# One hybrid streaming convolution encoder layer with final RMS norm

A Trainium2 kernel in Tile, and a series of changes to it. Each change is traced through the code, then its result is given.

Activations are held channel-major: eight `X` tiles of 128 channels by 576 tokens (512 prompt, 64 sample) stay in SBUF for the whole kernel. `Stream` brings weight chunks in by DMA and splits each into a rounded `hi` part and a `lo` remainder, and `mm` forms each product from three matmuls into a `mm` tile of PSUM. The RMS scale is applied when a product leaves PSUM, so `xg` holds unnormalised, gain-scaled pairs, and `Sum` collects squares that a matmul with `ones` adds across partitions. Two feed-forward blocks enclose the gated convolutions, of which the 31-tap one runs its taps on VectorE at background priority; `finish2` makes its last output tiles in two token halves, so that the first half can be normalised and stored early. Semaphores are generated from tile accesses, and each pool tag hands out its slots in the order of the tiles' first writes.

## The reference

~~~python
import jax, jax.numpy as jnp
from jax import lax
import numpy as np
D_MODEL = 1024
BATCH = 1
SEQ = 512
DEPTH = 1
DEC_BATCH = 1
DEC_SEQ = 64
PAST_LEN = 512
CHUNK = 64
D_A = D_MODEL
D_B = D_MODEL
CONV_A_WIDTH = 3
CONV_B_WIDTH = 31
D_FF = 2816
D_IN = 3 * D_A + 2 * D_B + 2 * D_MODEL
EPS = 1e-6
kernel_name = "hybrid_streaming_conv_encoder_step"
def rms_norm(x, g):
    xf = x.astype(jnp.float32)
    y = xf * lax.rsqrt(jnp.mean(xf * xf, axis=-1, keepdims=True) + EPS)
    return (y * g.astype(jnp.float32)).astype(x.dtype)
def layer_norm(x, g, b):
    xf = x.astype(jnp.float32)
    mu = jnp.mean(xf, axis=-1, keepdims=True)
    var = jnp.mean(jnp.square(xf - mu), axis=-1, keepdims=True)
    y = (xf - mu) * lax.rsqrt(var + EPS)
    return (y * g.astype(jnp.float32) + b.astype(jnp.float32)).astype(x.dtype)
def swiglu_ffn(x, w_gate_up, w_down):
    gate, up = jnp.split(x @ w_gate_up, 2, axis=-1)
    return (jax.nn.silu(gate) * up) @ w_down
def causal_depthwise_conv(x, hist, w):
    width = w.shape[0]
    xp = jnp.concatenate([hist.astype(x.dtype), x], axis=1)
    y = lax.conv_general_dilated(
        xp, w[:, None, :].astype(x.dtype), window_strides=(1,), padding="VALID",
        dimension_numbers=("NWC", "WIO", "NWC"), feature_group_count=x.shape[-1])
    new_hist = xp[:, xp.shape[1] - (width - 1):]
    return y, new_hist
def encoder_layer(x, hist_a, hist_b, ffn1_norm, ffn1_w_gate_up, ffn1_w_down, mix_norm, w_in,
                  conv_a_w, conv_b_w, conv_b_bias, conv_b_ln_g, conv_b_ln_b,
                  w_a_out, w_b_out, w_out, ffn2_norm, ffn2_w_gate_up, ffn2_w_down):
    x = x + 0.5 * swiglu_ffn(rms_norm(x, ffn1_norm), ffn1_w_gate_up, ffn1_w_down)
    h = rms_norm(x, mix_norm)
    p = h @ w_in
    cuts = [D_A, 2 * D_A, 3 * D_A, 3 * D_A + 2 * D_B, 3 * D_A + 2 * D_B + D_MODEL]
    a_b, a_c, a_v, b_u, gate_a, gate_b = jnp.split(p, cuts, axis=-1)
    a_conv, new_a = causal_depthwise_conv(a_c * a_v, hist_a, conv_a_w)
    y_a = (a_b * a_conv) @ w_a_out
    glu = b_u[..., :D_B] * jax.nn.sigmoid(b_u[..., D_B:])
    b_conv, new_b = causal_depthwise_conv(glu, hist_b, conv_b_w)
    b_act = jax.nn.silu(layer_norm(b_conv + conv_b_bias, conv_b_ln_g, conv_b_ln_b))
    y_b = b_act @ w_b_out
    merged = jax.nn.sigmoid(gate_a) * y_a + jax.nn.sigmoid(gate_b) * y_b
    x = x + merged @ w_out
    x = x + 0.5 * swiglu_ffn(rms_norm(x, ffn2_norm), ffn2_w_gate_up, ffn2_w_down)
    return x, new_a, new_b
def setup_inputs(seed: int = 0) -> dict:
    key = jax.random.key(seed)
    k = jax.random.split(key, 24)
    f32 = jnp.float32
    def nrm(kk, shape, scale):
        return jax.random.normal(kk, shape, f32) * scale
    def gain(kk, shape):
        return 1.0 + 0.02 * jax.random.normal(kk, shape, f32)
    L = DEPTH
    return {
        "x_prompt": nrm(k[0], (BATCH, SEQ, D_MODEL), 1.0),
        "x_sample": nrm(k[1], (DEC_BATCH, DEC_SEQ, D_MODEL), 1.0),
        "cache_conv_a": nrm(k[2], (L, DEC_BATCH, CONV_A_WIDTH - 1, D_A), 1.0),
        "cache_conv_b": nrm(k[3], (L, DEC_BATCH, CONV_B_WIDTH - 1, D_B), 1.0),
        "ffn1_norm": gain(k[4], (L, D_MODEL)),
        "ffn1_w_gate_up": nrm(k[5], (L, D_MODEL, 2 * D_FF), D_MODEL ** -0.5),
        "ffn1_w_down": nrm(k[6], (L, D_FF, D_MODEL), D_FF ** -0.5),
        "mix_norm": gain(k[7], (L, D_MODEL)),
        "w_in": nrm(k[8], (L, D_MODEL, D_IN), D_MODEL ** -0.5),
        "conv_a_w": nrm(k[9], (L, CONV_A_WIDTH, D_A), CONV_A_WIDTH ** -0.5),
        "conv_b_w": nrm(k[10], (L, CONV_B_WIDTH, D_B), CONV_B_WIDTH ** -0.5),
        "conv_b_bias": nrm(k[11], (L, D_B), 0.02),
        "conv_b_ln_g": gain(k[12], (L, D_B)),
        "conv_b_ln_b": nrm(k[13], (L, D_B), 0.02),
        "w_a_out": nrm(k[14], (L, D_A, D_MODEL), D_A ** -0.5),
        "w_b_out": nrm(k[15], (L, D_B, D_MODEL), D_B ** -0.5),
        "w_out": nrm(k[16], (L, D_MODEL, D_MODEL), D_MODEL ** -0.5),
        "ffn2_norm": gain(k[17], (L, D_MODEL)),
        "ffn2_w_gate_up": nrm(k[18], (L, D_MODEL, 2 * D_FF), D_MODEL ** -0.5),
        "ffn2_w_down": nrm(k[19], (L, D_FF, D_MODEL), D_FF ** -0.5),
        "final_norm": gain(k[20], (D_MODEL,)),
    }
def reference(x_prompt, x_sample, cache_conv_a, cache_conv_b, ffn1_norm, ffn1_w_gate_up,
              ffn1_w_down, mix_norm, w_in, conv_a_w, conv_b_w, conv_b_bias, conv_b_ln_g,
              conv_b_ln_b, w_a_out, w_b_out, w_out, ffn2_norm, ffn2_w_gate_up, ffn2_w_down,
              final_norm):
    xp, xs = x_prompt, x_sample
    pa, pb, sa, sb = [], [], [], []
    for l in range(DEPTH):
        w = (ffn1_norm[l], ffn1_w_gate_up[l], ffn1_w_down[l], mix_norm[l], w_in[l],
             conv_a_w[l], conv_b_w[l], conv_b_bias[l], conv_b_ln_g[l], conv_b_ln_b[l],
             w_a_out[l], w_b_out[l], w_out[l], ffn2_norm[l], ffn2_w_gate_up[l], ffn2_w_down[l])
        zero_a = jnp.zeros((xp.shape[0], CONV_A_WIDTH - 1, D_A), xp.dtype)
        zero_b = jnp.zeros((xp.shape[0], CONV_B_WIDTH - 1, D_B), xp.dtype)
        xp, hpa, hpb = encoder_layer(xp, zero_a, zero_b, *w)
        xs, hsa, hsb = encoder_layer(xs, cache_conv_a[l], cache_conv_b[l], *w)
        pa.append(hpa); pb.append(hpb); sa.append(hsa); sb.append(hsb)
    y_prompt = rms_norm(xp, final_norm)
    y_sample = rms_norm(xs, final_norm)
    new_conv_a_prompt = jnp.stack(pa, axis=0)
    new_conv_b_prompt = jnp.stack(pb, axis=0)
    new_conv_a_sample = jnp.stack(sa, axis=0)
    new_conv_b_sample = jnp.stack(sb, axis=0)
    return (y_prompt, y_sample, new_conv_a_prompt, new_conv_b_prompt, new_conv_a_sample, new_conv_b_sample)
_drawn_inputs = setup_inputs
def setup_inputs(seed=0):
    import zlib
    import numpy as np
    out = dict(_drawn_inputs(seed))
    spreads = {}
    factors = {'ffn1_norm': 4.79,
     'conv_b_bias': 5.01,
     'conv_b_ln_g': 46.387,
     'conv_b_ln_b': 45.075,
     'ffn2_norm': 8.0,
     'final_norm': 8.704,
     'cache_conv_a': 5.662}
    for name, (base, spread) in spreads.items():
        noise = np.random.default_rng([zlib.crc32(name.encode()), seed]).standard_normal(out[name].shape)
        drawn = base * np.exp(spread * noise) if base else spread * noise
        out[name] = __import__('jax').numpy.asarray(drawn.astype(out[name].dtype))
    for name, factor in factors.items():
        out[name] = (out[name] * factor).astype(out[name].dtype)
    return out
~~~

## The kernel

This version passes the check below.

~~~python
from contextlib import ExitStack, contextmanager
import concourse.bass as bass
import concourse.tile as tile
from concourse import mybir
from concourse._compat import with_exitstack
F32 = mybir.dt.float32
F32R = mybir.dt.float32r
I32 = mybir.dt.int32
AF = mybir.ActivationFunctionType
ALU = mybir.AluOpType
P = 128
D = 1024
KT = D // P
DFF = 2816
FT = DFF // P
SEQ = 512
DSEQ = 64
T = SEQ + DSEQ
H = T // 2
EPS = 1e-6
WA, WB = 3, 31
HA, HB = WA - 1, WB - 1
LA = HA + SEQ + HA + DSEQ
LB = HB + SEQ + HB + DSEQ
R_N1, R_NM, R_N2, R_NF = 0, 1, 2, 3
R_CA = 4
R_CB = R_CA + WA
R_BIAS = R_CB + WB
R_LG, R_LB = R_BIAS + 1, R_BIAS + 2
R_HA = R_LB + 1
R_HB = R_HA + HA
NPAR = R_HB + HB
NHIST = 2 * HB + 2 * HA
GROUPS = (range(0, FT // 2), range(FT // 2, FT))
LATE = range(4, KT)
@with_exitstack
def tile_encoder_step(
    ctx: ExitStack,
    tc: tile.TileContext,
    x, params, ffn1_gu, ffn1_dn, w_in, w_a_out, w_b_out, w_out, ffn2_gu, ffn2_dn,
    y, hist,
):
    nc = tc.nc
    cpool = ctx.enter_context(tc.tile_pool(name="cpool", bufs=1))
    wraw = ctx.enter_context(tc.tile_pool(name="wraw", bufs=3))
    wsp = ctx.enter_context(tc.tile_pool(name="wsp", bufs=3))
    act = ctx.enter_context(tc.tile_pool(name="act", bufs=49))
    tmp = ctx.enter_context(tc.tile_pool(name="tmp", bufs=3))
    rpool = ctx.enter_context(tc.tile_pool(name="rpool", bufs=1))
    mmps = ctx.enter_context(tc.tile_pool(name="mmps", bufs=3, space=bass.MemoryType.PSUM))
    auxps = ctx.enter_context(tc.tile_pool(name="auxps", bufs=2, space=bass.MemoryType.PSUM))
    uid = [0]
    def nm(s):
        uid[0] += 1
        return f"{s}_{uid[0]}"
    def atile(dt=F32, n=T):
        return act.tile([P, LB], dt, tag="act", name=nm("act"))[:, :n]
    def ttile():
        return tmp.tile([P, T], F32, tag="tmp", name=nm("tmp"))
    def psum2():
        return mmps.tile([P, 2, 512], F32, tag="mm", name=nm("mm"))
    def halves(ap):
        return ap.rearrange("p (s n) -> p s n", s=2)
    def half(ap, s):
        return ap[:, s * H : (s + 1) * H]
    @contextmanager
    def background():
        at = tc.cur_priority
        tc.cur_priority = at + 1_000_000
        yield
        tc.cur_priority = at
    ones = cpool.tile([P, P], F32, tag="ones", name="ones")
    nc.gpsimd.memset(ones, 1.0)
    prm = cpool.tile([P, KT, NPAR], F32, tag="prm", name="prm")
    nc.scalar.dma_start(prm, params.rearrange("p (j r) -> p j r", j=KT))
    hst = cpool.tile([P, KT, NHIST], F32, tag="hst", name="hst")
    X = [cpool.tile([P, T], F32, tag=f"x{j}", name=f"x{j}") for j in range(KT)]
    def par(j, r, n=1):
        return prm[:, j, r : r + n]
    class Stream:
        def __init__(self, ahead):
            self.src, self.ready, self.ahead, self.done = [], {}, ahead, 0
        def add(self, w, row0, k, col0, eng="dve", kept=False):
            ap = w[0, row0 : row0 + k * P, col0 : col0 + P].rearrange("(k p) n -> p k n", p=P)
            self.src.append((ap, k, eng, kept))
            return len(self.src) - 1
        def prep(self):
            n = self.done
            self.done += 1
            ap, k, eng, kept = self.src[n]
            raw = wraw.tile([P, KT, P], F32, tag="raw", name=nm("raw"))[:, :k, :]
            nc.sync.dma_start(raw, ap)
            if kept:
                hi, lo = (atile(F32R, k * P).rearrange("p (k n) -> p k n", n=P) for _ in range(2))
            else:
                hi, lo = (
                    wsp.tile([P, KT, P], F32R, tag=t, name=nm(t))[:, :k, :] for t in ("whi", "wlo")
                )
            nc.scalar.copy(hi, raw)
            e = nc.gpsimd if eng == "pool" else nc.vector
            e.tensor_tensor(lo, raw, hi.bitcast(F32), op=ALU.subtract)
            self.ready[n] = (hi, lo)
        def get(self, n):
            while self.done < min(len(self.src), n + 1 + self.ahead):
                self.prep()
            return self.ready.pop(n)
    ws = Stream(2)
    plan = {}
    def plan_tile(name, w, row0, ks, col0, **how):
        plan[name] = []
        for k in ks:
            plan[name].append(ws.add(w, row0, k, col0, **how))
            row0 += k * P
    FIRST = [("f1", "g", 0), ("f1", "u", 0), ("f1", "g", 1)]
    def gu_col(part, i):
        return i * P + (DFF if part == "u" else 0)
    def plan_ffn(f, gu, dn):
        for g, grp in enumerate(GROUPS):
            for i in grp:
                for part in "gu":
                    if (f, part, i) not in plan:
                        plan_tile((f, part, i), gu, 0, (KT,), gu_col(part, i))
            for j in range(KT):
                kept = f == "f2" and g == 1 and j in LATE
                plan_tile(
                    (f, "d", g, j), dn, grp[0] * P, (4, 4, 3) if kept else (6, 5), j * P, kept=kept
                )
    for name in FIRST:
        plan[name] = []
    for c in range(2):
        for name in FIRST:
            plan[name].append(ws.add(ffn1_gu, c * 4 * P, 4, gu_col(*name[1:]), kept=True))
    plan_ffn("f1", ffn1_gu, ffn1_dn)
    for j in range(KT):
        for b in (4, 3):
            plan_tile(("p", b, j), w_in, 0, (KT,), b * D + j * P)
    for j in range(KT):
        for b in (1, 2, 0):
            plan_tile(("p", b, j), w_in, 0, (KT,), b * D + j * P, eng="pool")
    for j in range(KT):
        plan_tile(("p", 5, j), w_in, 0, (KT,), 5 * D + j * P, eng="pool")
        plan_tile(("ya", j), w_a_out, 0, (KT,), j * P, eng="pool")
    for j in range(KT):
        plan_tile(("p", 6, j), w_in, 0, (KT,), 6 * D + j * P, eng="pool")
    for j in range(KT):
        plan_tile(("yb", j), w_b_out, 0, (KT,), j * P)
    for j in range(KT):
        plan_tile(("o", j), w_out, 0, (KT,), j * P)
    plan_ffn("f2", ffn2_gu, ffn2_dn)
    def mm(ps, w, kk, xs, first, last, parts=(0, 1)):
        (whi, wlo), (xh, xl) = w, xs
        for n, (a, b) in enumerate(((whi, xh), (whi, xl), (wlo, xh))):
            for s in parts:
                nc.tensor.matmul(
                    ps[:, s, :H], a[:, kk, :], half(b, s),
                    start=first and n == 0, stop=last and n == 2,
                )
    def chunks(name):
        got = []
        for n in plan[name]:
            w = ws.get(n)
            got += [(w, kk) for kk in range(ws.src[n][1])]
        return got
    early = {}
    def product(name, xs):
        if name in early:
            return early.pop(name)[:, :, :H]
        ps = psum2()
        k = 0
        for n in plan[name]:
            w = ws.get(n)
            for kk in range(ws.src[n][1]):
                mm(ps, w, kk, xs[k], k == 0, k == len(xs) - 1)
                k += 1
        return ps[:, :, :H]
    def split(v):
        hi, lo = atile(F32R), atile(F32R)
        nc.scalar.copy(hi, v)
        nc.vector.tensor_tensor(lo, v, hi.bitcast(F32), op=ALU.subtract)
        return hi, lo
    def split_scaled(v, g):
        hi, lo = atile(F32R), atile(F32R)
        nc.scalar.activation(hi, v, AF.Copy, scale=g)
        nc.vector.scalar_tensor_tensor(lo, v, g, hi.bitcast(F32), op0=ALU.mult, op1=ALU.subtract)
        return hi, lo
    class Sum:
        def __init__(self):
            self.acc = rpool.tile([P, T], F32, tag="acc", name=nm("acc"), bufs=2)
            self.n, self.last = 0, None
        def out(self):
            self.n += 1
            if self.n == 1:
                return self.acc
            self.last = ttile()
            return self.last
        def add(self, e):
            if 1 < self.n < KT:
                e.tensor_tensor(self.acc, self.acc, self.last, op=ALU.add)
        def square(self, v, e=None):
            nc.scalar.activation(self.out(), v, AF.Square)
            self.add(e or nc.gpsimd)
        def total(self, s):
            p = auxps.tile([P, 512], F32, tag="aux", name=nm("aux"))[:, :H]
            nc.tensor.matmul(p, ones, half(self.acc, s), start=True, stop=False)
            nc.tensor.matmul(p, ones, half(self.last, s), start=False, stop=True)
            return p
    def rsqrt(out, a, scr):
        nc.vector.tensor_scalar(
            out.bitcast(I32), a.bitcast(I32), -0.5, 1597463007.0, op0=ALU.mult, op1=ALU.add
        )
        for _ in range(3):
            nc.vector.scalar_tensor_tensor(scr, out, -0.5, out, op0=ALU.mult, op1=ALU.mult)
            nc.vector.tensor_tensor(scr, scr, a, op=ALU.mult)
            nc.vector.scalar_tensor_tensor(out, scr, 1.5, out, op0=ALU.add, op1=ALU.mult)
    def rstd(total, parts=(0, 1)):
        a = rpool.tile([P, T], F32, tag="ra", name=nm("ra"))
        r = rpool.tile([P, T], F32, tag="r", name=nm("r"), bufs=2)
        for s in parts:
            nc.vector.tensor_scalar(
                half(a, s), total.total(s), 1.0 / D, EPS, op0=ALU.mult, op1=ALU.add
            )
        span = slice(parts[0] * H, (parts[-1] + 1) * H)
        rsqrt(r[:, span], a[:, span], ttile()[:, span])
        return r
    ss = Sum()
    xg = []
    for j in range(KT):
        nc.sync.dma_start(X[j], x[j * P : (j + 1) * P, :])
        if j < 2 * len(FIRST):
            ws.prep()
        xg.append(split_scaled(X[j], par(j, R_N1)))
    for j in range(KT):
        ss.square(X[j])
    first = {name: psum2() for name in FIRST}
    firstw = {name: [ws.ready.pop(n) for n in plan[name]] for name in FIRST}
    for k in range(KT):
        for name in FIRST:
            mm(first[name], firstw[name][k // 4], k % 4, xg[k], k == 0, k == KT - 1)
    early.update(first)
    def update(j, ps):
        nc.vector.scalar_tensor_tensor(halves(X[j]), ps, 0.5, halves(X[j]), op0=ALU.mult, op1=ALU.add)
    def ffn(f, xg, sums, finish):
        R = None
        for g, grp in enumerate(GROUPS):
            hs = []
            for i in grp:
                t = ttile()
                ps = product((f, "g", i), xg)
                if R is None:
                    R = rstd(sums)
                nc.vector.tensor_tensor(halves(t), ps, halves(R), op=ALU.mult)
                nc.scalar.activation(t, t, AF.Silu)
                nc.gpsimd.tensor_tensor(t, t, R, op=ALU.mult)
                ps = product((f, "u", i), xg)
                nc.vector.tensor_tensor(halves(t), ps, halves(t), op=ALU.mult)
                hs.append(split(t))
            if g == 0:
                for j in range(KT):
                    update(j, product((f, "d", g, j), hs))
            else:
                finish(hs)
    def finish1(hs):
        for j in range(KT):
            update(j, product(("f1", "d", 1, j), hs))
            nxg.append(split_scaled(X[j], par(j, R_NM)))
            nss.square(X[j])
    nss, nxg = Sum(), []
    ffn("f1", xg, ss, finish1)
    ss, xg = nss, nxg
    def gated(name, xs, t, dst, h):
        ps = product(name, xs)
        for d0, s, n0, n in ((h, 0, 0, H), (h + H, 1, 0, SEQ - H), (2 * h + SEQ, 1, SEQ - H, DSEQ)):
            nc.vector.tensor_tensor(
                dst[:, d0 : d0 + n], ps[:, s, n0 : n0 + n], t[:, s * H + n0 : s * H + n0 + n],
                op=ALU.mult,
            )
    def history(dst, h, j, r_h, col):
        nc.gpsimd.memset(dst[:, :h], 0.0)
        nc.gpsimd.tensor_copy(dst[:, h + SEQ : 2 * h + SEQ], par(j, r_h, h))
    def keep_history(src, h, length, j, col):
        nc.gpsimd.tensor_copy(hst[:, j, col : col + h], src[:, SEQ : SEQ + h])
        nc.gpsimd.tensor_copy(hst[:, j, col + h : col + 2 * h], src[:, length - h : length])
    lnsum = Sum()
    R = None
    C = []
    for j in range(KT):
        t = ttile()
        ps = product(("p", 4, j), xg)
        if R is None:
            R = rstd(ss)
        nc.vector.tensor_tensor(halves(t), ps, halves(R), op=ALU.mult)
        nc.scalar.activation(t, t, AF.Sigmoid)
        nc.gpsimd.tensor_tensor(t, t, R, op=ALU.mult)
        G = atile(F32, LB)
        history(G, HB, j, R_HB, 0)
        gated(("p", 3, j), xg, t, G, HB)
        keep_history(G, HB, LB, j, 0)
        with background():
            N = LB - HB
            w = atile(F32, N)
            nc.vector.tensor_scalar(
                w, G[:, 0:N], par(j, R_CB), par(j, R_BIAS), op0=ALU.mult, op1=ALU.add
            )
            for k in range(1, WB - 1):
                nc.vector.scalar_tensor_tensor(
                    w, G[:, k : k + N], par(j, R_CB + k), w, op0=ALU.mult, op1=ALU.add
                )
            k = WB - 1
            c = atile()
            for o, i, n in ((0, 0, SEQ), (SEQ, HB + SEQ, DSEQ)):
                nc.vector.scalar_tensor_tensor(
                    c[:, o : o + n], G[:, i + k : i + k + n], par(j, R_CB + k), w[:, i : i + n],
                    op0=ALU.mult, op1=ALU.add,
                )
            nc.gpsimd.tensor_copy(lnsum.out(), c)
            lnsum.add(nc.gpsimd)
        C.append(c)
    AB = []
    for j in range(KT):
        t = ttile()
        ps = product(("p", 1, j), xg)
        nc.vector.tensor_tensor(halves(t), ps, halves(R), op=ALU.mult)
        nc.gpsimd.tensor_tensor(t, t, R, op=ALU.mult)
        G = atile(F32, LA)
        history(G, HA, j, R_HA, 2 * HB)
        gated(("p", 2, j), xg, t, G, HA)
        keep_history(G, HA, LA, j, 2 * HB)
        N = LA - HA
        w = atile(F32, N)
        nc.scalar.activation(w, G[:, 0:N], AF.Copy, scale=par(j, R_CA))
        for k in range(1, WA):
            nc.vector.scalar_tensor_tensor(
                w, G[:, k : k + N], par(j, R_CA + k), w, op0=ALU.mult, op1=ALU.add
            )
        a = ttile()
        for o, i, n in ((0, 0, SEQ), (SEQ, HA + SEQ, DSEQ)):
            nc.gpsimd.tensor_tensor(a[:, o : o + n], w[:, i : i + n], R[:, o : o + n], op=ALU.mult)
        ps = product(("p", 0, j), xg)
        nc.vector.tensor_tensor(halves(a), ps, halves(a), op=ALU.mult)
        AB.append(split(a))
    nc.scalar.dma_start(hist.rearrange("(j p) n -> p j n", p=P), hst)
    M = []
    for j in range(KT):
        t = ttile()
        ps = product(("p", 5, j), xg)
        nc.vector.tensor_tensor(halves(t), ps, halves(R), op=ALU.mult)
        nc.scalar.activation(t, t, AF.Sigmoid)
        ps = product(("ya", j), AB)
        m = atile()
        nc.vector.tensor_tensor(halves(m), ps, halves(t), op=ALU.mult)
        M.append(m)
    SGB = []
    for j in range(KT):
        sg = atile()
        ps = product(("p", 6, j), xg)
        nc.vector.tensor_tensor(halves(sg), ps, halves(R), op=ALU.mult)
        nc.scalar.activation(sg, sg, AF.Sigmoid)
        SGB.append(sg)
    mu = rpool.tile([P, T], F32, tag="ra", name="mu")
    for s in range(2):
        nc.scalar.mul(half(mu, s), lnsum.total(s), 1.0 / D)
    var = Sum()
    for j in range(KT):
        nc.vector.tensor_tensor(C[j], C[j], mu, op=ALU.subtract)
        var.square(C[j], nc.vector if j % 2 else nc.gpsimd)
    RL = rstd(var)
    BA = []
    for j in range(KT):
        nc.vector.tensor_tensor(C[j], C[j], RL, op=ALU.mult)
        t = ttile()
        nc.scalar.activation(t, C[j], AF.Sigmoid, scale=par(j, R_LG), bias=par(j, R_LB))
        nc.vector.tensor_scalar(C[j], C[j], par(j, R_LG), par(j, R_LB), op0=ALU.mult, op1=ALU.add)
        nc.vector.tensor_tensor(t, t, C[j], op=ALU.mult)
        BA.append(split(t))
    MS = []
    for j in range(KT):
        ps = product(("yb", j), BA)
        nc.vector.tensor_tensor(halves(SGB[j]), ps, halves(SGB[j]), op=ALU.mult)
        nc.vector.tensor_tensor(M[j], M[j], SGB[j], op=ALU.add)
        MS.append(split(M[j]))
    ss = Sum()
    xg = []
    for j in range(KT):
        ps = product(("o", j), MS)
        nc.vector.tensor_tensor(halves(X[j]), ps, halves(X[j]), op=ALU.add)
        xg.append(split_scaled(X[j], par(j, R_N2)))
        ss.square(X[j])
    def finish2(hs):
        fsum = Sum()
        for j in range(LATE[0]):
            update(j, product(("f2", "d", 1, j), hs))
            fsum.square(X[j])
        late = {}
        ydst = y.rearrange("(q a p) t -> q p a t", a=2, p=P)
        for s in range(2):
            fsum.n = LATE[0]
            for j in LATE:
                if s == 0:
                    late[j] = chunks(("f2", "d", 1, j))
                ps = psum2()
                for k, (w, kk) in enumerate(late[j]):
                    mm(ps, w, kk, hs[k], k == 0, k == len(hs) - 1, parts=(s,))
                xj = half(X[j], s)
                nc.vector.scalar_tensor_tensor(xj, ps[:, s, :H], 0.5, xj, op0=ALU.mult, op1=ALU.add)
                sq = half(fsum.out(), s)
                nc.scalar.activation(sq, xj, AF.Square)
                if j < KT - 1:
                    nc.gpsimd.tensor_tensor(half(fsum.acc, s), half(fsum.acc, s), sq, op=ALU.add)
            ys = []
            for q in range(KT // 2):
                yt = atile()
                for a in range(2):
                    nc.scalar.activation(
                        half(yt, a), half(X[2 * q + a], s), AF.Copy, scale=par(2 * q + a, R_NF)
                    )
                ys.append(yt)
            RF = half(rstd(fsum, (s,)), s)
            for q, yt in enumerate(ys):
                e = nc.gpsimd if q == 1 else nc.vector
                for a in range(2):
                    e.tensor_tensor(half(yt, a), half(yt, a), RF, op=ALU.mult)
                d = nc.scalar if q % 2 else nc.sync
                d.dma_start(ydst[q, :, :, s * H : (s + 1) * H], halves(yt))
    ffn("f2", xg, ss, finish2)
_WEIGHTS = [
    'ffn1_w_gate_up', 'ffn1_w_down', 'w_in', 'w_a_out', 'w_b_out', 'w_out', 'ffn2_w_gate_up',
    'ffn2_w_down',
]
def kernel(**inputs):
    import numpy as _np
    import concourse.bacc as _bacc
    import concourse.tile as _tile
    from concourse import mybir as _mybir
    from concourse.bass_utils import run_bass_kernel_spmd as _run
    def rows(name):
        return _np.asarray(inputs[name]).reshape(-1, D)
    x = _np.ascontiguousarray(_np.concatenate([rows('x_prompt'), rows('x_sample')]).T)
    params = _np.concatenate([rows(n) for n in (
        'ffn1_norm', 'mix_norm', 'ffn2_norm', 'final_norm', 'conv_a_w', 'conv_b_w', 'conv_b_bias',
        'conv_b_ln_g', 'conv_b_ln_b', 'cache_conv_a', 'cache_conv_b')])
    params = _np.ascontiguousarray(
        params.reshape(NPAR, KT, P).transpose(2, 1, 0)).reshape(P, KT * NPAR)
    nc = _bacc.Bacc("TRN2", target_bir_lowering=False, num_devices=1)
    arrays, args = {}, []
    given = {'x': x, 'params': params}
    given.update((n, _np.ascontiguousarray(inputs[n])) for n in _WEIGHTS)
    for name, a in given.items():
        arrays[f"in_{name}_dram"] = a
        args.append(nc.dram_tensor(f"in_{name}_dram", a.shape, _mybir.dt.from_np(a.dtype), kind="ExternalInput").ap())
    for name, shape in (("y", (D, T)), ("hist", (D, NHIST))):
        args.append(nc.dram_tensor(f"out_{name}_dram", shape, F32, kind="ExternalOutput").ap())
    with _tile.TileContext(nc) as tc:
        tile_encoder_step(tc, *args)
    r = _run(nc, [arrays], core_ids=[0]).results[0]
    y = _np.ascontiguousarray(r["out_y_dram"].T)
    hist = _np.ascontiguousarray(r["out_hist_dram"].T)[None, None]
    b, a = 2 * HB, 2 * HB + HA
    return (
        y[None, :SEQ], y[None, SEQ:],
        hist[:, :, b:a], hist[:, :, :HB], hist[:, :, a:], hist[:, :, HB:b],
    )
~~~

## The check

Each version is built for the chip and then run in the instruction-level simulator with its race detector on. The run must end, and the outputs must be finite and agree with the reference within bounds. A version can fail by a data race (a PSUM bank conflict among them), a semaphore race, a deadlock, NaN or inf, wrong values, a read of memory that it has not written, or a refusal by the build. The simulator fills memory that was never written with NaN and refuses most reads of bytes that still belong to an earlier tile. Tile gives a tile its slot at its first write; tiles of one tag take their slots in the order in which the code first writes them, while other ready work may be reordered; a deadlock over slots is found when the kernel is built.

## Change 1, to the kernel above

~~~diff
--- before.py
+++ after.py
@@ -44,7 +44,8 @@
     cpool = ctx.enter_context(tc.tile_pool(name="cpool", bufs=1))
     wraw = ctx.enter_context(tc.tile_pool(name="wraw", bufs=3))
     wsp = ctx.enter_context(tc.tile_pool(name="wsp", bufs=3))
-    act = ctx.enter_context(tc.tile_pool(name="act", bufs=49))
+    act = ctx.enter_context(tc.tile_pool(name="act", bufs=38))
+    conv = ctx.enter_context(tc.tile_pool(name="conv", bufs=KT))
     tmp = ctx.enter_context(tc.tile_pool(name="tmp", bufs=3))
     rpool = ctx.enter_context(tc.tile_pool(name="rpool", bufs=1))
     mmps = ctx.enter_context(tc.tile_pool(name="mmps", bufs=3, space=bass.MemoryType.PSUM))
~~~

The change cuts `act` from 49 slots to 38 and opens a pool `conv` of `KT` slots, from which no tile is taken. Two things are to be checked: whether 38 slots of `act` hold `xg`, `C`, `AB` and `M` while all are still needed, and whether 38 slots hold `hs` and the kept weight chunks through both passes of `finish2`.

`xg` holds 16 tiles, read last by the `("p", 6, j)` products. `C` holds 8 until the `BA` loop. Each turn of the `AB` loop keeps a pair from `split(a)` until `("ya", 7)`. After turn 6, `act` holds 16 + 8 + 14 = 38 tiles, every slot. Turn 7 needs `G`, first written by `nc.gpsimd.memset(dst[:, :h], 0.0)`, and this write waits.

Without `G`, `("p", 2, 7)` cannot drain. Without `a`, `("p", 0, 7)` cannot drain, and the next `t`, queued behind `a` in `tmp`, cannot drain `("p", 5, 0)`. These hold all three `mm` slots, so `("ya", 0)` cannot start, and behind it lie `("ya", 7)` and the `("p", 6, j)` products that release `AB` and `xg`. `C` leaves through later `tmp` tiles. The circle is closed.

In `finish2`, `hs` takes 22 slots, leaving eight pairs for `LATE`'s twelve; they end inside `j = 6`, before any second-pass product may open. That second fault lies later in the code, so the memset stops first.

Verdict: it deadlocks.

Result: the version deadlocked.

~~~text
DeadlockException: Deadlock detected!
Tile act_663_6825 (needed by I-6826, InstMemset from kernel.py::279) is waiting for a slot of tag 'act' of pool 'act' (bufs=38); all of that tag's slots are held by act_351_3547, act_352_3548, act_360_3632, act_361_3633, act_370_3719, act_371_3720, act_380_3806, act_381_3807, act_390_3893, act_391_3894, act_400_3980, act_401_3981, act_410_4067, act_411_4068, act_420_4154, act_421_4155, act_440_4335, act_452_4492, act_465_4651, act_478_4810, act_491_4969, act_504_5128, act_517_5287, act_530_5446, act_548_5635, act_549_5636, act_566_5823, act_567_5824, act_584_6011, act_585_6012, act_602_6199, a [cut]
Tile mm_681_7014 (needed by I-7021, InstMatmult from kernel.py::155) is waiting for a slot of tag 'mm' of pool 'mmps' (bufs=3); all of that tag's slots are held by mm_664_6828, mm_670_6895, mm_677_6957.
[cut]
~~~

## Change 2, to the kernel above

~~~diff
--- before.py
+++ after.py
@@ -389,7 +389,7 @@
         fsum = Sum()
         for j in range(LATE[0]):
             update(j, product(("f2", "d", 1, j), hs))
-            fsum.square(X[j])
+            fsum.square(X[j], nc.gpsimd)
         late = {}
         ydst = y.rearrange("(q a p) t -> q p a t", a=2, p=P)
         for s in range(2):
@@ -439,7 +439,7 @@
         'ffn1_norm', 'mix_norm', 'ffn2_norm', 'final_norm', 'conv_a_w', 'conv_b_w', 'conv_b_bias',
         'conv_b_ln_g', 'conv_b_ln_b', 'cache_conv_a', 'cache_conv_b')])
     params = _np.ascontiguousarray(
-        params.reshape(NPAR, KT, P).transpose(2, 1, 0)).reshape(P, KT * NPAR)
+        params.reshape(NPAR, KT, P).transpose(2, 0, 1)).reshape(P, NPAR * KT)
     nc = _bacc.Bacc("TRN2", target_bir_lowering=False, num_devices=1)
     arrays, args = {}, []
     given = {'x': x, 'params': params}
~~~

The change passes `nc.gpsimd` explicitly to `fsum.square` in `finish2` and makes the host lay out `params` with the parameter row ahead of the channel tile. Two things are to be checked: whether the additions into `fsum.acc` keep their engine and order, and whether the host's column order of `params` matches the `(j r)` view loaded into `prm` and read by `par`.

`square` ends with `self.add(e or nc.gpsimd)`. The old call passed no engine, so `e` was `None` and GpSimd did the addition. The new call passes `nc.gpsimd`, which selects the same engine for the same instructions in the same order. The sum in `fsum.acc` is unchanged.

The host now transposes to (partition, row, tile), so row `r` of channel tile `j` lands in column `r * 8 + j`. The load still reads `params.rearrange("p (j r) -> p j r", j=KT)`, so `prm[:, j, r]` is column `j * 73 + r`. Both layouts have 584 columns, so every shape agrees and the build has nothing to refuse.

For `par(1, R_N1)` the column is 73 = 9 * 8 + 1, which is row 9, the third tap of `conv_b_w`, in place of `ffn1_norm`. `par(0, R_NM)` is column 1, which is `ffn1_norm` of the next channel tile. Norm gains, taps, biases and cached histories are all mixed up, so `y` and `hist` are computed from wrong parameters.

Verdict: it gives wrong values.

Result: the version gave wrong values.

~~~text
output 0 (1, 512, 1024): relative error 1.020e+00 (under 2e-2 is asked for); farthest at (0, 360, 20): -7.864773750305176 for 35.50053787231445
output 1 (1, 64, 1024): relative error 1.020e+00 (under 2e-2 is asked for); farthest at (0, 1, 2): 12.637479782104492 for -26.78407859802246
output 2 (1, 1, 2, 1024): relative error 4.264e+00 (under 2e-2 is asked for); farthest at (0, 0, 0, 836): 31.346738815307617 for 0.1189156174659729
output 3 (1, 1, 30, 1024): relative error 2.113e+00 (under 2e-2 is asked for); farthest at (0, 0, 16, 288): -5.596245765686035 for 1.06105375289917
output 4 (1, 1, 2, 1024): relative error 3.197e+00 (under 2e-2 is asked for); farthest at (0, 0, 1, 575): -20.912052154541016 for 0.013833324424922466
[cut]
~~~

## Change 3, to the kernel above

~~~diff
--- before.py
+++ after.py
@@ -44,8 +44,9 @@
     cpool = ctx.enter_context(tc.tile_pool(name="cpool", bufs=1))
     wraw = ctx.enter_context(tc.tile_pool(name="wraw", bufs=3))
     wsp = ctx.enter_context(tc.tile_pool(name="wsp", bufs=3))
-    act = ctx.enter_context(tc.tile_pool(name="act", bufs=49))
-    tmp = ctx.enter_context(tc.tile_pool(name="tmp", bufs=3))
+    act = ctx.enter_context(tc.tile_pool(name="act", bufs=42))
+    conv = ctx.enter_context(tc.tile_pool(name="conv", bufs=KT))
+    tmp = ctx.enter_context(tc.tile_pool(name="tmp", bufs=4))
     rpool = ctx.enter_context(tc.tile_pool(name="rpool", bufs=1))
     mmps = ctx.enter_context(tc.tile_pool(name="mmps", bufs=3, space=bass.MemoryType.PSUM))
     auxps = ctx.enter_context(tc.tile_pool(name="auxps", bufs=2, space=bass.MemoryType.PSUM))
~~~

The change cuts `act` from 49 slots to 42, raises `tmp` from 3 to 4, and opens a pool `conv` from which no tile is taken. Two things are to be checked: whether 42 slots of `act` hold `xg`, `C`, `AB` and the growing `M` together, and whether 42 slots hold `hs` and the kept chunks in `late` until the second pass of `finish2`.

`xg` holds 16 tiles until the `("p", 6, j)` products, `C` holds 8 until the `BA` loop, and `AB` holds 16 until `("ya", 7)`, since every `ya` product reads all of them. That is 40 of 42 slots. `M[0]` and `M[1]` take the last two. The first write of `M[2]`, `nc.vector.tensor_tensor(halves(m), ps, halves(t), op=ALU.mult)`, waits.

The result of `("ya", 2)` therefore stays in `mm`. `("p", 5, 3)` and `("p", 5, 4)` drain into `t`, but `("ya", 3)` and `("ya", 4)` stay, because `M[3]` and `M[4]` queue behind `M[2]`. All three `mm` slots are held, so `("p", 5, 5)` cannot start, and `("ya", 7)`, which would release `AB`, lies behind it. The `t` of turn 5 is never written, so the later `tmp` tiles through which `BA` releases `C` wait too. Nothing returns a slot.

In `finish2`, 42 - 22 = 20 slots take ten kept pairs. The tenth opens `j = 7`, after which the second pass can run `j = 4` and release six slots. That place holds, but the `M` loop comes first and stops.

Verdict: it deadlocks.

Result: the version deadlocked.

~~~text
DeadlockException: Deadlock detected!
Tile act_705_7299 (needed by I-7300, InstTensorTensor from kernel.py::351) is waiting for a slot of tag 'act' of pool 'act' (bufs=42); all of that tag's slots are held by act_351_3547, act_352_3548, act_360_3632, act_361_3633, act_370_3719, act_371_3720, act_380_3806, act_381_3807, act_390_3893, act_391_3894, act_400_3980, act_401_3981, act_410_4067, act_411_4068, act_420_4154, act_421_4155, act_440_4335, act_452_4492, act_465_4651, act_478_4810, act_491_4969, act_504_5128, act_517_5287, act_530_5446, act_548_5635, act_549_5636, act_566_5823, act_567_5824, act_584_6011, act_585_6012, act_602_6 [cut]
Tile mm_727_7532 (needed by I-7539, InstMatmult from kernel.py::155) is waiting for a slot of tag 'mm' of pool 'mmps' (bufs=3); all of that tag's slots are held by mm_701_7244, mm_711_7359, mm_721_7474.
[cut]
~~~

## Change 4, to the kernel above

~~~diff
--- before.py
+++ after.py
@@ -44,7 +44,8 @@
     cpool = ctx.enter_context(tc.tile_pool(name="cpool", bufs=1))
     wraw = ctx.enter_context(tc.tile_pool(name="wraw", bufs=3))
     wsp = ctx.enter_context(tc.tile_pool(name="wsp", bufs=3))
-    act = ctx.enter_context(tc.tile_pool(name="act", bufs=49))
+    act = ctx.enter_context(tc.tile_pool(name="act", bufs=38))
+    conv = ctx.enter_context(tc.tile_pool(name="conv", bufs=KT))
     tmp = ctx.enter_context(tc.tile_pool(name="tmp", bufs=3))
     rpool = ctx.enter_context(tc.tile_pool(name="rpool", bufs=1))
     mmps = ctx.enter_context(tc.tile_pool(name="mmps", bufs=3, space=bass.MemoryType.PSUM))
@@ -55,6 +56,8 @@
         return f"{s}_{uid[0]}"
     def atile(dt=F32, n=T):
         return act.tile([P, LB], dt, tag="act", name=nm("act"))[:, :n]
+    def ctile():
+        return conv.tile([P, T], F32, tag="c", name=nm("c"))
     def ttile():
         return tmp.tile([P, T], F32, tag="tmp", name=nm("tmp"))
     def psum2():
@@ -199,6 +202,14 @@
         def square(self, v, e=None):
             nc.scalar.activation(self.out(), v, AF.Square)
             self.add(e or nc.gpsimd)
+        def plain(self, v):
+            self.n += 1
+            if self.n == 1:
+                nc.gpsimd.tensor_copy(self.acc, v)
+            elif self.n < KT:
+                nc.gpsimd.tensor_tensor(self.acc, self.acc, v, op=ALU.add)
+            else:
+                self.last = v
         def total(self, s):
             p = auxps.tile([P, 512], F32, tag="aux", name=nm("aux"))[:, :H]
             nc.tensor.matmul(p, ones, half(self.acc, s), start=True, stop=False)
@@ -297,23 +308,23 @@
         keep_history(G, HB, LB, j, 0)
         with background():
             N = LB - HB
-            w = atile(F32, N)
-            nc.vector.tensor_scalar(
-                w, G[:, 0:N], par(j, R_CB), par(j, R_BIAS), op0=ALU.mult, op1=ALU.add
-            )
-            for k in range(1, WB - 1):
-                nc.vector.scalar_tensor_tensor(
-                    w, G[:, k : k + N], par(j, R_CB + k), w, op0=ALU.mult, op1=ALU.add
+            w = [
+                conv.tile([P, LB], F32, tag="w", name=nm("w"), bufs=2)[:, :N] for _ in range(2)
+            ]
+            for k in range(WB):
+                wk, gk, tap = w[k % 2], G[:, k : k + N], par(j, R_CB + k)
+                if k == 0:
+                    nc.vector.tensor_scalar(wk, gk, tap, par(j, R_BIAS), op0=ALU.mult, op1=ALU.add)
+                elif k == 1:
+                    nc.vector.tensor_scalar(wk, gk, tap, None, op0=ALU.mult)
+                else:
+                    nc.vector.scalar_tensor_tensor(wk, gk, tap, wk, op0=ALU.mult, op1=ALU.add)
+            c = ctile()
+            for o, i, n in ((0, 0, SEQ), (SEQ, HB + SEQ, DSEQ)):
+                nc.vector.tensor_tensor(
+                    c[:, o : o + n], w[0][:, i : i + n], w[1][:, i : i + n], op=ALU.add
                 )
-            k = WB - 1
-            c = atile()
-            for o, i, n in ((0, 0, SEQ), (SEQ, HB + SEQ, DSEQ)):
-                nc.vector.scalar_tensor_tensor(
-                    c[:, o : o + n], G[:, i + k : i + k + n], par(j, R_CB + k), w[:, i : i + n],
-                    op0=ALU.mult, op1=ALU.add,
-                )
-            nc.gpsimd.tensor_copy(lnsum.out(), c)
-            lnsum.add(nc.gpsimd)
+            lnsum.plain(c)
         C.append(c)
     AB = []
     for j in range(KT):
~~~

The change moves `C` and the convolution accumulators into `conv`, splits the taps over two accumulators, sums `c` through `plain`, and cuts `act` to 38 slots. Two things are to be checked: whether the two `w` tiles together count every tap and the bias exactly once in `c`, and whether 38 slots of `act` hold `hs` with the kept chunks of `LATE` in `finish2`.

`w[k % 2]` takes even `k` from 0 to 30, 16 taps, in `w[0]`, and odd `k` from 1 to 29, 15 taps, in `w[1]`. Only `k == 0` adds `par(j, R_BIAS)`, and `k == 1` starts `w[1]` by a plain multiply. The last slice ends at 30 + 606 = 636 = `LB`. `c` is `w[0]` plus `w[1]`, so all 31 taps and the bias count once.

In `finish2`, `hs` is 22 tiles, read by every late product in both passes. Each `j` of `LATE` keeps three chunks of two tiles, 24 in all. The 38 - 22 = 16 remaining slots take eight pairs: three for `j = 4`, three for `j = 5`, two for `j = 6`. The ninth pair waits at `nc.scalar.copy(hi, raw)`.

Kept pairs and `hs` are released only by products of `s = 1`. The first of these needs a `ps` that follows, in tag `mm`, the `ps` of `j = 7` in `s = 0`. That one is first written from the tenth pair, which queues behind the ninth. The ninth waits for a release that waits for the tenth: a deadlock.

Verdict: it deadlocks.

Result: the version deadlocked.

~~~text
DeadlockException: Deadlock detected!
Tile act_1298_13188 (needed by I-13190, InstTensorCopy from kernel.py::102) is waiting for a slot of tag 'act' of pool 'act' (bufs=38); all of that tag's slots are held by act_1131_11549, act_1132_11550, act_1142_11668, act_1143_11669, act_1153_11787, act_1154_11788, act_1164_11906, act_1165_11907, act_1175_12025, act_1176_12026, act_1186_12144, act_1187_12145, act_1197_12263, act_1198_12264, act_1208_12382, act_1209_12383, act_1219_12501, act_1220_12502, act_1230_12620, act_1231_12621, act_1241_12739, act_1242_12740, act_1269_12994, act_1270_12995, act_1272_13036, act_1273_13037, act_1276_130 [cut]
[cut]
~~~

## Change 5, to the kernel above

~~~diff
--- before.py
+++ after.py
@@ -32,7 +32,7 @@
 NPAR = R_HB + HB
 NHIST = 2 * HB + 2 * HA
 GROUPS = (range(0, FT // 2), range(FT // 2, FT))
-LATE = range(4, KT)
+LATE = range(5, KT)
 @with_exitstack
 def tile_encoder_step(
     ctx: ExitStack,
@@ -44,8 +44,9 @@
     cpool = ctx.enter_context(tc.tile_pool(name="cpool", bufs=1))
     wraw = ctx.enter_context(tc.tile_pool(name="wraw", bufs=3))
     wsp = ctx.enter_context(tc.tile_pool(name="wsp", bufs=3))
-    act = ctx.enter_context(tc.tile_pool(name="act", bufs=49))
-    tmp = ctx.enter_context(tc.tile_pool(name="tmp", bufs=3))
+    act = ctx.enter_context(tc.tile_pool(name="act", bufs=42))
+    conv = ctx.enter_context(tc.tile_pool(name="conv", bufs=KT))
+    tmp = ctx.enter_context(tc.tile_pool(name="tmp", bufs=4))
     rpool = ctx.enter_context(tc.tile_pool(name="rpool", bufs=1))
     mmps = ctx.enter_context(tc.tile_pool(name="mmps", bufs=3, space=bass.MemoryType.PSUM))
     auxps = ctx.enter_context(tc.tile_pool(name="auxps", bufs=2, space=bass.MemoryType.PSUM))
@@ -55,6 +56,8 @@
         return f"{s}_{uid[0]}"
     def atile(dt=F32, n=T):
         return act.tile([P, LB], dt, tag="act", name=nm("act"))[:, :n]
+    def ctile():
+        return conv.tile([P, T], F32, tag="c", name=nm("c"))
     def ttile():
         return tmp.tile([P, T], F32, tag="tmp", name=nm("tmp"))
     def psum2():
@@ -199,6 +202,14 @@
         def square(self, v, e=None):
             nc.scalar.activation(self.out(), v, AF.Square)
             self.add(e or nc.gpsimd)
+        def plain(self, v):
+            self.n += 1
+            if self.n == 1:
+                nc.gpsimd.tensor_copy(self.acc, v)
+            elif self.n < KT:
+                nc.gpsimd.tensor_tensor(self.acc, self.acc, v, op=ALU.add)
+            else:
+                self.last = v
         def total(self, s):
             p = auxps.tile([P, 512], F32, tag="aux", name=nm("aux"))[:, :H]
             nc.tensor.matmul(p, ones, half(self.acc, s), start=True, stop=False)
@@ -213,7 +224,7 @@
             nc.vector.tensor_tensor(scr, scr, a, op=ALU.mult)
             nc.vector.scalar_tensor_tensor(out, scr, 1.5, out, op0=ALU.add, op1=ALU.mult)
     def rstd(total, parts=(0, 1)):
-        a = rpool.tile([P, T], F32, tag="ra", name=nm("ra"))
+        a = ttile()
         r = rpool.tile([P, T], F32, tag="r", name=nm("r"), bufs=2)
         for s in parts:
             nc.vector.tensor_scalar(
@@ -230,7 +241,7 @@
             ws.prep()
         xg.append(split_scaled(X[j], par(j, R_N1)))
     for j in range(KT):
-        ss.square(X[j])
+        ss.square(X[j], nc.vector)
     first = {name: psum2() for name in FIRST}
     firstw = {name: [ws.ready.pop(n) for n in plan[name]] for name in FIRST}
     for k in range(KT):
@@ -297,23 +308,23 @@
         keep_history(G, HB, LB, j, 0)
         with background():
             N = LB - HB
-            w = atile(F32, N)
-            nc.vector.tensor_scalar(
-                w, G[:, 0:N], par(j, R_CB), par(j, R_BIAS), op0=ALU.mult, op1=ALU.add
-            )
-            for k in range(1, WB - 1):
-                nc.vector.scalar_tensor_tensor(
-                    w, G[:, k : k + N], par(j, R_CB + k), w, op0=ALU.mult, op1=ALU.add
+            w = [
+                conv.tile([P, LB], F32, tag="w", name=nm("w"), bufs=2)[:, :N] for _ in range(2)
+            ]
+            for k in range(WB):
+                wk, gk, tap = w[k % 2], G[:, k : k + N], par(j, R_CB + k)
+                if k == 0:
+                    nc.vector.tensor_scalar(wk, gk, tap, par(j, R_BIAS), op0=ALU.mult, op1=ALU.add)
+                elif k == 1:
+                    nc.vector.tensor_scalar(wk, gk, tap, None, op0=ALU.mult)
+                else:
+                    nc.vector.scalar_tensor_tensor(wk, gk, tap, wk, op0=ALU.mult, op1=ALU.add)
+            c = ctile()
+            for o, i, n in ((0, 0, SEQ), (SEQ, HB + SEQ, DSEQ)):
+                nc.vector.tensor_tensor(
+                    c[:, o : o + n], w[0][:, i : i + n], w[1][:, i : i + n], op=ALU.add
                 )
-            k = WB - 1
-            c = atile()
-            for o, i, n in ((0, 0, SEQ), (SEQ, HB + SEQ, DSEQ)):
-                nc.vector.scalar_tensor_tensor(
-                    c[:, o : o + n], G[:, i + k : i + k + n], par(j, R_CB + k), w[:, i : i + n],
-                    op0=ALU.mult, op1=ALU.add,
-                )
-            nc.gpsimd.tensor_copy(lnsum.out(), c)
-            lnsum.add(nc.gpsimd)
+            lnsum.plain(c)
         C.append(c)
     AB = []
     for j in range(KT):
@@ -356,7 +367,7 @@
         nc.vector.tensor_tensor(halves(sg), ps, halves(R), op=ALU.mult)
         nc.scalar.activation(sg, sg, AF.Sigmoid)
         SGB.append(sg)
-    mu = rpool.tile([P, T], F32, tag="ra", name="mu")
+    mu = ttile()
     for s in range(2):
         nc.scalar.mul(half(mu, s), lnsum.total(s), 1.0 / D)
     var = Sum()
~~~

The change moves `C` and two convolution accumulators into `conv`, resizes `act` and `tmp`, shortens `LATE`, and takes `mu` and the `a` of `rstd` from `tmp`. Two things are to be checked: whether four `tmp` slots serve `mu`, `a`, the scratch and each `Sum.last` without a circular wait, and whether 42 slots of `act` hold `hs` with the kept chunks in `finish2`.

`rstd` reads `self.last` through `total`, writes `a`, then the scratch: three `tmp` tiles. In `ffn` the call `t = ttile()` stands earlier, but `t` is first written from `R`, so its slot comes after them and four suffice. `last` is free after the `total` matmuls, and `a` and the scratch after `rsqrt`. `mu` lives through the `var` loop beside the `last` tiles, each of which `add` frees before the eighth. `mu`'s last reader, the subtract of `C[7]`, precedes the eighth square, so `rstd(var)` again needs only `last`, `a` and the scratch. Only `a` waits for a later `tmp` tile, the scratch; `last` and every earlier tile are freed without it, so a slot comes.

In `finish2`, `hs` is 11 * 2 = 22 tiles, and `LATE` now has three values of `j` with three pairs each, 18 tiles. That is 40 of 42. The other two slots serve the `yt` tiles: the multiply by `RF` needs only `tmp`, `rpool` and `auxps`, so each `yt` reaches its DMA and hands its slot on. Both passes run to the end. With `C` in `conv`, the `M` loop needs at most 16 + 16 + 8 = 40 slots.

Verdict: it passes the check.

Result: the version passed the check.

## Change 6, to the kernel above

~~~diff
--- before.py
+++ after.py
@@ -32,7 +32,7 @@
 NPAR = R_HB + HB
 NHIST = 2 * HB + 2 * HA
 GROUPS = (range(0, FT // 2), range(FT // 2, FT))
-LATE = range(4, KT)
+LATE = range(5, KT)
 @with_exitstack
 def tile_encoder_step(
     ctx: ExitStack,
@@ -44,7 +44,8 @@
     cpool = ctx.enter_context(tc.tile_pool(name="cpool", bufs=1))
     wraw = ctx.enter_context(tc.tile_pool(name="wraw", bufs=3))
     wsp = ctx.enter_context(tc.tile_pool(name="wsp", bufs=3))
-    act = ctx.enter_context(tc.tile_pool(name="act", bufs=49))
+    act = ctx.enter_context(tc.tile_pool(name="act", bufs=38))
+    conv = ctx.enter_context(tc.tile_pool(name="conv", bufs=KT))
     tmp = ctx.enter_context(tc.tile_pool(name="tmp", bufs=3))
     rpool = ctx.enter_context(tc.tile_pool(name="rpool", bufs=1))
     mmps = ctx.enter_context(tc.tile_pool(name="mmps", bufs=3, space=bass.MemoryType.PSUM))
@@ -55,6 +56,8 @@
         return f"{s}_{uid[0]}"
     def atile(dt=F32, n=T):
         return act.tile([P, LB], dt, tag="act", name=nm("act"))[:, :n]
+    def ctile():
+        return conv.tile([P, T], F32, tag="c", name=nm("c"))
     def ttile():
         return tmp.tile([P, T], F32, tag="tmp", name=nm("tmp"))
     def psum2():
@@ -199,6 +202,14 @@
         def square(self, v, e=None):
             nc.scalar.activation(self.out(), v, AF.Square)
             self.add(e or nc.gpsimd)
+        def plain(self, v):
+            self.n += 1
+            if self.n == 1:
+                nc.gpsimd.tensor_copy(self.acc, v)
+            elif self.n < KT:
+                nc.gpsimd.tensor_tensor(self.acc, self.acc, v, op=ALU.add)
+            else:
+                self.last = v
         def total(self, s):
             p = auxps.tile([P, 512], F32, tag="aux", name=nm("aux"))[:, :H]
             nc.tensor.matmul(p, ones, half(self.acc, s), start=True, stop=False)
@@ -297,7 +308,7 @@
         keep_history(G, HB, LB, j, 0)
         with background():
             N = LB - HB
-            w = atile(F32, N)
+            w = conv.tile([P, LB], F32, tag="w", name=nm("w"), bufs=2)[:, :N]
             nc.vector.tensor_scalar(
                 w, G[:, 0:N], par(j, R_CB), par(j, R_BIAS), op0=ALU.mult, op1=ALU.add
             )
@@ -306,14 +317,13 @@
                     w, G[:, k : k + N], par(j, R_CB + k), w, op0=ALU.mult, op1=ALU.add
                 )
             k = WB - 1
-            c = atile()
+            c = ctile()
             for o, i, n in ((0, 0, SEQ), (SEQ, HB + SEQ, DSEQ)):
                 nc.vector.scalar_tensor_tensor(
                     c[:, o : o + n], G[:, i + k : i + k + n], par(j, R_CB + k), w[:, i : i + n],
                     op0=ALU.mult, op1=ALU.add,
                 )
-            nc.gpsimd.tensor_copy(lnsum.out(), c)
-            lnsum.add(nc.gpsimd)
+            lnsum.plain(c)
         C.append(c)
     AB = []
     for j in range(KT):
~~~

The change moves `C` and the accumulator `w` into `conv`, sums `c` through `plain`, cuts `act` to 38 slots, and starts `LATE` at 5. Two things are to be checked: whether `plain` leaves in `acc` and `last` the full sum that `total` reads, and whether 38 slots of `act` hold what is live in the `M` loop and in `finish2`.

`plain` copies `C[0]` into `acc` on its first call, adds `C[1]` to `C[6]` on calls two to seven, and sets `last` to `C[7]` on the eighth. `total` adds `acc` and `last`, eight terms. `C[7]` is first overwritten by the subtraction of `mu`, which is made from both totals, so they read it first.

In the `M` loop, `xg` 16, `AB` 16 and `M[0]` to `M[5]` fill 38 slots, and `M[6]` waits. `("ya", 6)` then holds one `mm` slot, `("p", 5, 7)` drains into a free `tmp` slot, and `("ya", 7)` runs in the remaining `mm` room. It is the last reader of `AB`, so 16 slots return.

In `finish2`, `hs` takes 22 slots and eight of nine kept pairs take 16. The ninth is the third chunk of `j = 7`, whose `ps` the seventh pair has already opened. The second pass may therefore open `j = 5` in another `mm` slot. Its matmuls are the last readers of three pairs, six slots return, and the ninth pair is written.

Verdict: it passes the check.

Result: the version passed the check.

## Change 7, on top of change 6

~~~diff
--- before.py
+++ after.py
@@ -32,7 +32,7 @@
 NPAR = R_HB + HB
 NHIST = 2 * HB + 2 * HA
 GROUPS = (range(0, FT // 2), range(FT // 2, FT))
-LATE = range(5, KT)
+LATE = range(4, KT)
 @with_exitstack
 def tile_encoder_step(
     ctx: ExitStack,
~~~

The change starts `LATE` at 4 instead of 5, so one more tile's down-projection weights are kept in `act` across both passes of `finish2`. Two things are to be checked: whether 38 slots of `act` hold `hs` together with every kept chunk in `late`, and whether `fsum.n` and `fsum.acc` still count each `X[j]` once per half.

In `finish2`, `hs` is 22 tiles that every late product reads in both passes. `LATE` now covers `j` = 4 to 7, each with three chunks of two kept tiles, 24 in all. The 16 slots beside `hs` take eight pairs: three for `j = 4`, three for `j = 5` and two for `j = 6`. The third chunk of `j = 6` is the ninth pair, and its `nc.scalar.copy(hi, raw)` waits for a slot.

A pair is freed only after its `s = 1` matmuls. Tag `mm` gives `j = 7` of `s = 0` its `ps` before `j = 4` of `s = 1`. That `ps` is first written from the tenth pair, which queues behind the ninth in `act`. So the ninth waits for `s = 1`, `s = 1` for the tenth, and the tenth for the ninth, although two `mm` slots are free.

`fsum.n = LATE[0]` restarts each half at 4, after squares of `X[0]` to `X[3]`. `X[4]` to `X[6]` are added by half and `X[7]` stays in `last`, so the count is right. The slots alone stop the build.

Verdict: it deadlocks.

Result: the version deadlocked.

~~~text
DeadlockException: Deadlock detected!
Tile act_1290_13172 (needed by I-13174, InstTensorCopy from kernel.py::102) is waiting for a slot of tag 'act' of pool 'act' (bufs=38); all of that tag's slots are held by act_1123_11533, act_1124_11534, act_1134_11652, act_1135_11653, act_1145_11771, act_1146_11772, act_1156_11890, act_1157_11891, act_1167_12009, act_1168_12010, act_1178_12128, act_1179_12129, act_1189_12247, act_1190_12248, act_1200_12366, act_1201_12367, act_1211_12485, act_1212_12486, act_1222_12604, act_1223_12605, act_1233_12723, act_1234_12724, act_1261_12978, act_1262_12979, act_1264_13020, act_1265_13021, act_1268_130 [cut]
[cut]
~~~

## Change 8, to the kernel above

~~~diff
--- before.py
+++ after.py
@@ -32,7 +32,10 @@
 NPAR = R_HB + HB
 NHIST = 2 * HB + 2 * HA
 GROUPS = (range(0, FT // 2), range(FT // 2, FT))
-LATE = range(4, KT)
+LATE = range(5, KT)
+FIRST_KS = (1, 3, 4)
+FIRST_AT = (1, 3)
+WARM = 10
 @with_exitstack
 def tile_encoder_step(
     ctx: ExitStack,
@@ -44,8 +47,9 @@
     cpool = ctx.enter_context(tc.tile_pool(name="cpool", bufs=1))
     wraw = ctx.enter_context(tc.tile_pool(name="wraw", bufs=3))
     wsp = ctx.enter_context(tc.tile_pool(name="wsp", bufs=3))
-    act = ctx.enter_context(tc.tile_pool(name="act", bufs=49))
-    tmp = ctx.enter_context(tc.tile_pool(name="tmp", bufs=3))
+    act = ctx.enter_context(tc.tile_pool(name="act", bufs=42))
+    conv = ctx.enter_context(tc.tile_pool(name="conv", bufs=KT))
+    tmp = ctx.enter_context(tc.tile_pool(name="tmp", bufs=4))
     rpool = ctx.enter_context(tc.tile_pool(name="rpool", bufs=1))
     mmps = ctx.enter_context(tc.tile_pool(name="mmps", bufs=3, space=bass.MemoryType.PSUM))
     auxps = ctx.enter_context(tc.tile_pool(name="auxps", bufs=2, space=bass.MemoryType.PSUM))
~~~

The change starts `LATE` at 5, adds three constants that nothing reads, cuts `act` to 42 slots, raises `tmp` to 4, and opens a pool `conv` that supplies no tile. Two things are to be checked: whether 42 slots of `act` hold `hs` and the kept chunks in `finish2`, and whether 42 slots hold `xg`, `C`, `AB` and `M` while all are needed.

In `finish2`, `hs` takes 22 slots and the three values of `j` in `LATE` keep 3 * 3 * 2 = 18 tiles, 40 of 42. The `yt` tiles pass through the last two slots, since `RF` needs no `act` tile. That place holds.

In the `M` loop, `C` still comes from `atile`. `xg` holds 16 tiles until the `("p", 6, j)` products, `C` 8 until the `BA` loop, and `AB` 16 until `("ya", 7)`. `M[0]` and `M[1]` bring `act` to 42, and the multiply that first writes `M[2]`, `nc.vector.tensor_tensor(halves(m), ps, halves(t), op=ALU.mult)`, waits.

`("ya", 2)` then cannot leave PSUM, nor can `("ya", 3)` and `("ya", 4)`, whose targets `M[3]` and `M[4]` queue behind `M[2]`. The three `mm` slots are full, so `("p", 5, 5)` cannot start. Behind it wait `("ya", 7)`, which would free `AB`, and the products that would free `xg`. The `t` of turn 5 stays unwritten, and with it every later `tmp` tile that `BA` needs to free `C`. `M[2]` gets no slot: a deadlock.

Verdict: it deadlocks.

Result: the version deadlocked.

~~~text
DeadlockException: Deadlock detected!
Tile act_705_7299 (needed by I-7300, InstTensorTensor from kernel.py::354) is waiting for a slot of tag 'act' of pool 'act' (bufs=42); all of that tag's slots are held by act_351_3547, act_352_3548, act_360_3632, act_361_3633, act_370_3719, act_371_3720, act_380_3806, act_381_3807, act_390_3893, act_391_3894, act_400_3980, act_401_3981, act_410_4067, act_411_4068, act_420_4154, act_421_4155, act_440_4335, act_452_4492, act_465_4651, act_478_4810, act_491_4969, act_504_5128, act_517_5287, act_530_5446, act_548_5635, act_549_5636, act_566_5823, act_567_5824, act_584_6011, act_585_6012, act_602_6 [cut]
Tile mm_727_7532 (needed by I-7539, InstMatmult from kernel.py::158) is waiting for a slot of tag 'mm' of pool 'mmps' (bufs=3); all of that tag's slots are held by mm_701_7244, mm_711_7359, mm_721_7474.
[cut]
~~~

## Change 9, on top of change 6

~~~diff
--- before.py
+++ after.py
@@ -32,7 +32,7 @@
 NPAR = R_HB + HB
 NHIST = 2 * HB + 2 * HA
 GROUPS = (range(0, FT // 2), range(FT // 2, FT))
-LATE = range(5, KT)
+LATE = range(4, KT)
 @with_exitstack
 def tile_encoder_step(
     ctx: ExitStack,
@@ -44,9 +44,9 @@
     cpool = ctx.enter_context(tc.tile_pool(name="cpool", bufs=1))
     wraw = ctx.enter_context(tc.tile_pool(name="wraw", bufs=3))
     wsp = ctx.enter_context(tc.tile_pool(name="wsp", bufs=3))
-    act = ctx.enter_context(tc.tile_pool(name="act", bufs=38))
+    act = ctx.enter_context(tc.tile_pool(name="act", bufs=42))
     conv = ctx.enter_context(tc.tile_pool(name="conv", bufs=KT))
-    tmp = ctx.enter_context(tc.tile_pool(name="tmp", bufs=3))
+    tmp = ctx.enter_context(tc.tile_pool(name="tmp", bufs=4))
     rpool = ctx.enter_context(tc.tile_pool(name="rpool", bufs=1))
     mmps = ctx.enter_context(tc.tile_pool(name="mmps", bufs=3, space=bass.MemoryType.PSUM))
     auxps = ctx.enter_context(tc.tile_pool(name="auxps", bufs=2, space=bass.MemoryType.PSUM))
~~~

The change starts `LATE` at 4 instead of 5, raises `act` from 38 slots to 42, and raises `tmp` from 3 to 4. Two things are to be checked: whether all pools together, with `conv` and the `ra` tile, fit the SBUF available per partition, and whether 42 slots of `act` hold `hs` and the kept chunks in `late` until the second pass of `finish2`.

Rounded to 32 bytes, an `act` or `w` tile takes 2,560 bytes per partition. `act` takes 42 * 2,560 = 107,520, `conv` 18,432 + 5,120, `tmp` 9,216, `rpool` with `ra` 11,520, `wraw` 12,288, `wsp` 24,576 and `cpool` 23,328. The sum is 212,000. The Trainium skill's SBUF page gives about 208 KiB usable, 212,992 bytes, so the pools fit.

In `finish2`, `hs` takes 22 slots and the other 20 take ten of the twelve kept pairs. The eleventh is the second chunk of `j = 7`. The tenth, its first chunk, already lets `j = 7` of `s = 0` write its `ps`, so `j = 4` of `s = 1` may open the next `mm` tile, and its matmuls are ready.

They are the last readers of three pairs, so six slots return, and pairs eleven and twelve are written. `j = 7` then resumes its sum intact: each `mm` tile has its own two banks, and by the skill's PSUM page a group's start clears written-bits only in the bank it writes.

Verdict: it passes the check.

Result: the version passed the check.
